# A change to a kernel

A Trainium2 kernel in raw Bass. Each change is traced through the code before it is run; then its result is given, and at the end why.

## The inputs

From the reference program:

~~~python
D_MODEL = 1024
BATCH = 1
SEQ = 512
DEPTH = 1
GRID_W = 64
CTX_LEN = 256
MIX_WIDTH = D_MODEL
RWKV_WIDTH = MIX_WIDTH // 2
HEAD_SIZE = 64
RWKV_HEADS = RWKV_WIDTH // HEAD_SIZE
FNET_WIDTH = MIX_WIDTH - RWKV_WIDTH
FNET_GROUPS = 8
FNET_GROUP_W = FNET_WIDTH // FNET_GROUPS
DECAY_LORA = 64
ICLR_LORA = 64
GATE_LORA = 128
N_DIR = 2
SHIFT_WIDTH = 3 * RWKV_WIDTH + N_DIR * (DECAY_LORA + ICLR_LORA + GATE_LORA)
IN_WIDTH = SHIFT_WIDTH + FNET_WIDTH
N_EXPERTS = 32
TOP_K = 4
D_FF = D_MODEL
SWIGLU_LIMIT = 7.0
SWIGLU_ALPHA = 1.702
EXPERT_BLOCK = 128
DEEPNORM_ALPHA = (2.0 * DEPTH) ** 0.25
DEEPNORM_BETA = (8.0 * DEPTH) ** -0.25
LN_EPS = 1e-5
GN_EPS = 64e-5
DEPTH_2 = 2
HEAD_DIM = 64
Q_BLOCK = 128
ROPE_THETA = 10000.0
EPS = 1e-6
NSA_HEADS = 8
NSA_KV_GROUPS = 2
NSA_CMP_LEN = 32
NSA_CMP_STRIDE = 16
NSA_CMP_HIDDEN = 128
NSA_SEL_LEN = 64
NSA_SEL_TOPK = 16
NSA_WINDOW = 512
FORCE_SCORE = 1e9
NSA_WIDTH = NSA_HEADS * HEAD_DIM
NSA_KV_WIDTH = NSA_KV_GROUPS * HEAD_DIM
def setup_inputs(seed=0):
    out = dict(first_inputs(seed))
    for name, value in second_inputs(seed + 1).items():
        if name != "x":
            out[name + "_2"] = value
    return out
def setup_inputs(seed=0):
    import zlib
    import numpy as np
    out = dict(_drawn_inputs(seed))
    spreads = {}
    factors = {'c_ctx': 2.88,
     'b_ada': 3.591,
     'w2_decay': 8.0,
     'a0': 3.39,
     'a2_iclr': 3.948,
     'r_k': 7.457,
     'k_k': 5.135,
     'k_a': 5.708,
     'gn_g': 8.0,
     'gn_b': 8.0,
     'b_fno': 8.0,
     'b_router': 8.0,
     'b1': 8.0,
     'b2': 8.0,
     'norm_g_2': 3.075,
     'mem_norm_g_2': 8.0,
     'nsa_q_norm_2': 8.0,
     'nsa_k_norm_2': 8.0,
     'cmp_pe_k_2': 8.0,
     'cmp_pe_v_2': 4.24,
     'fox_q_norm_2': 8.0,
     'fox_k_norm_2': 8.0,
     'mem_q_norm_2': 8.0,
     'mem_k_norm_2': 8.0}
    for name, (base, spread) in spreads.items():
        noise = np.random.default_rng([zlib.crc32(name.encode()), seed]).standard_normal(out[name].shape)
        drawn = base * np.exp(spread * noise) if base else spread * noise
        out[name] = __import__('jax').numpy.asarray(drawn.astype(out[name].dtype))
    for name, factor in factors.items():
        out[name] = (out[name] * factor).astype(out[name].dtype)
    return out
~~~

## The kernel

This version passes the check below. Parts that the changes do not touch are left out, as marked.

~~~python
from contextlib import ExitStack, contextmanager
import numpy as np
import concourse.bass as bass
from concourse import mybir
F32 = mybir.dt.float32
F32R = mybir.dt.float32r
I32 = mybir.dt.int32
U32 = mybir.dt.uint32
ALU = mybir.AluOpType
ACT = mybir.ActivationFunctionType
AX_X = mybir.AxisListType.X
P = 128
D = 1024
KD = D // P
SEQ = 512
CTX = 256
TT = SEQ // P
ALLT = SEQ + CTX
TA = ALLT // P
# ... lines 20 to 22 left out
HS = 64
SHIFT = 2048
FN = 512
E = 32
TOPK = 4
CH = 64
NCH = ALLT // CH
LATCH = SEQ // CH
# ... lines 31 to 38 left out
LAYERS = 2
# ... lines 40 to 42 left out
ROW_PLACE = ((0, 0), (0, 512), (0, 1024), (0, 1536), (0, 2048), (1, 0), (1, 288))
SILU_PIECES = ((1304, 1816), (3360, 3872), (4384, 4896))
NCMP = 31
RING = 20
# ... lines 47 to 50 left out
MAXB = 64
CTX_TILES = range(4, 14)
def constants():
    p = np.arange(P)[:, None]
    f = np.arange(P)[None, :]
    same = (p // CH) == (f // CH)
    small = {
        "ident": p == f,
        "upto": p <= f,
        "before": p < f,
        "ones": np.ones((P, P)),
        "iota": np.broadcast_to(f, (P, P)),
        "causal": np.where(f <= p, 0.0, NEG),
# ... lines 64 to 72 stand in the diff
    mixing = {
        "headones": same,
        "dirs": np.concatenate([lane < step, lane <= step, lane > step, lane >= step], 1),
        "restart": np.broadcast_to(np.arange(ALLT) % CH != 0, (P, ALLT)),
        "eye2": lane == step,
        "row0": np.broadcast_to(p % 32 == 0, (P, P)),
    }
    for b in (1, 2, 4, 8, 16, 32):
        pair = (lane // (2 * b)) == (step // (2 * b))
        low = pair & ((lane // b) % 2 == 1) & ((step // b) % 2 == 0)
# ... lines 83 to 109 left out
    def pack(tables):
        at, where, parts = 0, {}, []
# ... lines 112 to 128 left out
def stage(nc, *names):
    keep = ExitStack()
    sems = [keep.enter_context(nc.semaphore(f"{n}_{LEFT['turn']}")) for n in names]
# ... lines 132 to 143 left out
def bc(ap, axis, n):
    ap = ap.unsqueeze(axis)
    shape = list(ap.shape)
    shape[axis] = n
    return ap.to_broadcast(shape)
def turn(nc, bank, ident, groups):
    with stage(nc, "turned", "evac_v", "evac_a") as (block, turned, evac_v, evac_a):
# ... lines 151 to 161 left out
        def copies(eng, g):
            dst = groups[g][1]
            return dst, bank[g % 4][0:dst.shape[0], 0:dst.size() // dst.shape[0]]
        @block.vector
        def _(dve):
            for g in range(0, len(groups), 2):
                dve.wait_ge(turned, g + 1)
                dst, src = copies(dve, g)
                dve.tensor_copy(dst, src if dst.ndim == 2 else src.rearrange("p (a b) -> p a b", a=dst.shape[1])).then_inc(evac_v, 1)
        @block.scalar
        def _(act):
            for g in range(1, len(groups), 2):
                act.wait_ge(turned, g + 1)
                dst, src = copies(act, g)
                act.activation(dst, src if dst.ndim == 2 else src.rearrange("p (a b) -> p a b", a=dst.shape[1]), ACT.Copy).then_inc(evac_a, 1)
def front(nc, A, ps, T, Q, ring, first_weights, H, spill):
    S = T["s"]
    nq = 4
    ada_names = [f"ada_in{i}" for i in range(len(ring))]
    with stage(nc, *ada_names, "lat_in", "ctx_in", "tab_in", "col_in", "ln_in", "c_in", "w_first", "sig_ready", "wide_ready", "prod", "part_out",
               "cols", "mapped", "sel_ready", "var_ready", "root_ready", "scaled", "turned", "turned_out", "normed", "spilled", "hi_done", "lo_done",
               "dve_step", "pool_step") as sems:
# ... lines 184 to 188 left out
        mv = Q["stats"][:, 0:2 * TA].rearrange("p (t s) -> p t s", s=2)
# ... lines 190 to 280 left out
            dve.tensor_reduce(Q["sel"][:, :], S("ident").rearrange("p (j q) -> p q j", q=32)[:, 0:2, :], AX_X, ALU.add).then_inc(sel_ready, 1)
# ... lines 282 to 286 left out
                dve.tensor_tensor(x[:, t, :], x[:, t, :], Q["bias"][:, :], ALU.add).then_inc(normed, 1)
# ... lines 288 to 307 left out
            def strips(n):
                pe.wait_ge(ada_in[n], 16)
                for k in range(KD):
                    j = k % 4
                    last = pe.matmul(ps[32 * j:32 * j + 32, n, :], T["cpad"][:, k, :], ring[n][:, k, :], start=(k < 4), stop=(k >= 4))
                last.then_inc(prod, 1)
            def turn_rows(g):
                t, h = groups[g]
                pe.wait_ge(scaled, t + 1)
                if g >= 3:
                    pe.wait_ge(turned_out, g - 2)
                for i in range(4):
                    at = (4 * h + i) * P
                    last = pe.transpose(ps[:, T_BANKS[g % 3], i * P:(i + 1) * P], x[:, t, at:at + P], S("ident"))
                last.then_inc(turned, 1)
# ... lines 323 to 364 left out
        mu_in, mu_ready, lat, ctx, padded, kept, dve_step, padded_used, shift_done, squashed, w_hi, w_lo, wf_zeroed, tab_in, par_in, mix_in = sems[1 + nb:]
# ... lines 366 to 493 left out
    for part in range(2):
# ... lines 495 to 497 left out
        mm = pe.matmul(ps[:, bank, m * 256:(m + 1) * 256], rows[:, k, m * P:(m + 1) * P], weights[:, k, :, :].rearrange("p s d -> p (s d)"),
                       start=(k == 0), stop=(k == KD - 1))
    return mm
def keep_head(sp, kvrows, made, l, c, kept):
    for part in range(2):
        sp.dma_start(kvrows[l, part].rearrange("(m p) (h d) -> p m h d", p=P, h=4)[:, :, c, :], made[:, :, part * P:(part + 1) * P]).then_inc(kept, 16)
def rwkv_prepare(nc, A, ps, T, W, c, memt, kvrows, kv1_in):
    S = T["s"]
# ... lines 506 to 536 left out
            def turn_rows(g):
                src, _, ts = groups[g]
                if g >= 4:
                    pe.wait_ge(turned_out, g - 3)
                for i, t in enumerate(range(ts.start, ts.stop)):
                    last = pe.transpose(ps[:, T_BANKS[g % 4], i * P:(i + 1) * P], src(t), S("ident"))
                last.then_inc(turned, 1)
# ... lines 544 to 643 left out
                dve.scalar_tensor_tensor(out=W["arow"][:, d, 0:2 * TT, 1, :], in0=chunked[0], scalar=par[:, 4 + d:5 + d],
                                         in1=chunked[1], op0=ALU.mult, op1=ALU.mult).then_inc(rk_ready, 1)
# ... lines 646 to 659 left out
                dve.tensor_tensor(W["kt"][:, d, :], W["kd"][:, d, :], W["lw"][:, d, :], ALU.mult).then_inc(rows_ready, 1)
# ... lines 661 to 676 left out
    S = T["s"]
# ... lines 678 to 684 left out
    halves = [slice(0, HS), slice(HS, P)]
# ... lines 686 to 951 left out
    S = T["s"]
    order = [[LATCH + i for i in range(NCH - LATCH)] + list(range(LATCH)),
             [NCH - 1 - i for i in range(NCH - LATCH)] + [LATCH - 1 - i for i in range(LATCH)]]
    halves = [slice(0, HS), slice(HS, P)]
# ... lines 956 to 1002 left out
                pool.tensor_tensor(W["part"][0:1, q, :], W["part"][0:1, q, :], W["adab"][:, q * 512:(q + 1) * 512], ALU.add).then_inc(part_full, 1)
# ... lines 1004 to 1103 left out
def fourier(nc, A, ps, T, B, Y, memt):
    F = T["b"]
    halves = SEQ // 2
    with stage(nc, "folded", "folded_out", "chan", "chan_out", "pos", "pos_out", "mem_in", "mg_in", "mt", "mt_out", "mean_in", "root", "memt_kept",
# ... lines 1108 to 1143 left out
        def _(pe):
# ... lines 1145 to 1158 left out
            def turn_rows(g):
                for k in range(2):
                    for m in range(2):
                        at = (2 * g + k) * P
                        last = pe.transpose(ps[:, 2 + g % 2, (2 * k + m) * P:(2 * k + m + 1) * P], Y["mem"][:, m, at:at + P], T["s"]("ident"))
                last.then_inc(mt, 1)
# ... lines 1165 to 1192 left out
def mix_out(nc, A, ps, T, spill, H, K, N, kvrows, mods, mods_kept):
    S = T["s"]
    with stage(nc, "w_in0", "w_in1", "w_in2", "w_in3", "x_in", "gate_in", "mod_in", "row_hi", "row_lo", "hi_done", "lo_done", "prod", "dve_step", "pool_step",
               "kv_in", "kv_mean", "kv_root") as sems:
        block, w_in, (x_in, gate_in, mod_in, row_hi, row_lo, hi_done, lo_done, prod, dve_step, pool_step, kv_in, kv_mean, kv_root) = sems[0], sems[1:5], sems[5:]
# ... lines 1198 to 1219 left out
            done(pool.tensor_tensor(N["both"][:, :], N["bias"][:, :], N["scale"][:, :], ALU.mult))
            done(pool.tensor_tensor(N["shift"][:, :], N["shift"][:, :], N["both"][:, :], ALU.add))
            done(pool.tensor_tensor(N["scale"][:, :], N["scale"][:, :], N["gain"][:, :], ALU.mult))
# ... lines 1223 to 1239 left out
        def _(act):
# ... lines 1241 to 1246 left out
            act.activation(N["kr"][:, :], N["kr"][:, :], ACT.Sqrt).then_inc(kv_root, 1)
        @block.vector
        def _(dve):
            done = Chain(dve, dve_step)
            for j in range(4):
                at = slice(2 * j, 2 * j + 2)
                dve.wait_ge(row_hi, j + 1)
                dve.tensor_tensor(H["lo"][:, at, :], T["mixT"][:, at, :], H["hi"][:, at, :].bitcast(F32), ALU.subtract).then_inc(row_lo, 1)
            for q in range(4):
                dve.wait_ge(hi_done, q + 1)
                dve.tensor_tensor(K["lo"][q][:, :, :], K["raw"][q][:, :, :], K["hi"][q][:, :, :].bitcast(F32), ALU.subtract).then_inc(lo_done, 1)
            heads = N["kvr"][:, :, :].rearrange("p a (h s) -> p (a h) s", s=P)
            sq = N["hT"][:, 0:4, :].rearrange("p a (h s) -> p (a h) s", s=P)
            dve.wait_ge(kv_in, 32 * LAYERS)
# ... lines 1261 to 1266 left out
            for l in range(LAYERS):
                done(dve.tensor_tensor(heads[:, 8 * l:8 * l + 8, :], heads[:, 8 * l:8 * l + 8, :], bc(N["mkg"][:, l, :], 1, 8), ALU.mult))
            dve.wait_ge(gate_in, 16)
            dve.wait_ge(x_in, 16)
            for n in range(2):
                cut = slice(n * 512, (n + 1) * 512)
                for m in range(TT):
                    dve.wait_ge(prod, TT * n + m + 1)
# ... lines 1275 to 1292 stand in the diff
            sp.dma_start(R["br"][:, :], A["b_router"]).then_inc(in_, 16)
            for g in range(EARLY):
                sp.dma_start(M["raw"][:, (g + LATE_SLOTS) % RING, :, :], piece_source(A, g // 12, g % 12)).then_inc(raw_in[g], 16)
            for t in range(TT):
                sp.wait_ge(kept, t + 1)
                sp.dma_start(spill[:, t * D:(t + 1) * D], x[:, t, :]).then_inc(saved, 16)
            for g in range(EARLY, SPENT):
                if g == EARLY:
                    sp.wait_ge(kt, 2 * LAYERS)
                if g == EARLY + 1:
                    sp.wait_ge(saved, 16 * TT)
                if g == EARLY + 3:
                    sp.wait_ge(logit, 1)
                if g == EARLY + 6:
                    sp.wait_ge(h_ready, TT)
                sp.dma_start(M["raw"][:, (g + LATE_SLOTS) % RING, :, :], piece_source(A, g // 12, g % 12)).then_inc(raw_in[g], 16)
        @block.gpsimd
        def _(pool):
# ... lines 1311 to 1321 stand in the diff
                pe.wait_ge(h_ready, t + 1)
                if t >= 2:
                    pe.wait_ge(ht_out, t - 1)
# ... lines 1325 to 1335 stand in the diff
                    for m in range(2):
                        at = (2 * (i % 2) + j) * P
                        mm = pe.transpose(ps[:, 4 + i, (2 * j + m) * P:(2 * j + m + 1) * P], N["kvr"][:, 2 * (i // 2) + m, at:at + P], S("ident"))
                mm.then_inc(kt, 1)
            turn_rows(0)
# ... lines 1341 to 1395 stand in the diff
        def _(dve):
            done = Chain(dve, dve_step)
            for t in range(TT):
                done(dve.bn_aggr(mv[:, t, :], six[:, t, :, :]))
            dve.tensor_scalar(mv[:, :, 1], mv[:, :, 1], LN_EPS, None, ALU.add).then_inc(var_ready, 1)
            dve.wait_ge(root_ready, 1)
            done(dve.reciprocal(mv[:, :, 1], mv[:, :, 1]))
            dve.scalar_tensor_tensor(out=N["minus"][:, :], in0=mv[:, :, 0], scalar=-1.0, in1=mv[:, :, 1], op0=ALU.mult, op1=ALU.mult).then_inc(scaled, 1)
            for t in range(TT):
                dve.wait_ge(normed, t + 1)
# ... lines 1406 to 1417 stand in the diff
            dve.wait_ge(dve_step, done.n)
            done(dve.tensor_copy(R["i4f"][:, :, :], R["i8"][:, :, 0:TOPK]))
            eq = R["eq"][:, :, :].rearrange("p (t k) e -> p t k e", k=TOPK)
            by_expert = R["eq"][:, :, :].rearrange("p (t k) e -> p t e k", k=TOPK)
            part = R["part"][:, :, :].rearrange("p (t k) e -> p t k e", k=TOPK)
            part_by = R["part"][:, :, :].rearrange("p (t k) e -> p t e k", k=TOPK)
# ... lines 1424 to 1477 stand in the diff
    if s < 8:
        return w1[:, 2 * (s % 4):2 * (s % 4) + 2, (s // 4) * D:(s // 4 + 1) * D]
    return w2[:, 2 * (s - 8):2 * (s - 8) + 2, :]
def experts(nc, A, ps, T, R, M, raw_in, stored, cleared, gathered, rows_in, rows_out):
    S = T["s"]
    NP, NS, EU = 12, RING, RING // int(np.gcd(RING, 12))
    HT = 64
# ... lines 1485 to 1487 left out
    with stage(nc, "used", "indexed", "bias_in", "ready", "spread", "turned", "x_out", "summed", "biased", "mixed", "sig", "acted", "at", "at_out",
               "y_out", "written") as (
            block, used, indexed, bias_in, ready, spread, turned, x_out, summed, biased, mixed, sig, acted, at, at_out, y_out, written):
        def counter(eng, name, first=0):
            r = eng.alloc_register(name)
            eng.reg_mov(r, first)
            return r, lambda top=MAXB - 1: eng.snap(r, min_val=first, max_val=top)
# ... lines 1495 to 1499 left out
        def _(sp):
            r, now = counter(sp, "sp_blocks")
            def reload(e, j, count):
                sp.reg_add(r, r, blocks_of(sp, e))
                w = now(MAXB)
                for s in range(count):
                    slot, ahead = (NP * j + s) % NS, NS + s
# ... lines 1507 to 1509 left out
                    sp.dma_start(M["raw"][:, (slot + LATE_SLOTS) % RING, :, :], piece_source(A, source, ahead % NP)).then_inc(raw_in[slot], 16)
            sp.wait_ge(gathered, 16)
            for g in range(SPENT, NS):
                sp.dma_start(M["raw"][:, (g + LATE_SLOTS) % RING, :, :], piece_source(A, g // NP, g % NP)).then_inc(raw_in[g], 16)
# ... lines 1514 to 1517 left out
            for e in range(whole * EU, E):
                left = E * NP - NS - NP * e
                if left > 0:
                    reload(e, e % EU, min(NP, left))
        @block.gpsimd
        def _(pool):
            r, now = counter(pool, "pool_blocks")
            def gather(w):
# ... lines 1526 to 1534 stand in the diff
                first_bias = A["b1"][0, mine].rearrange("(p h n) -> h p n", p=2, h=2)
                for part in range(2):
                    pool.dma_start(M["biasrow"][32 * part:P:64, :].rearrange("h (p n) -> h p n", p=2), first_bias).then_inc(bias_in, 16)
                with pool.Fori(0, blocks_of(pool, e)) as _:
                    w = now(MAXB - 2)
                    gather(w + 1)
                    pool.reg_add(r, r, 1)
        @block.tensor
        def _(pe):
# ... lines 1544 to 1547 left out
            def turn_rows(w):
                pe.wait_ge(gathered, w * 16 + 16)
                for k in range(KD // 2):
                    mm = pe.transpose(ps[:, TURNED, k * P:(k + 1) * P], M["xrow"][:, k * P:(k + 1) * P], S("ident"))
                mm.then_inc(turned, 1)
            def expert(i, j):
                e = i * EU + j
                with pe.Fori(0, blocks_of(pe, e)) as _:
                    w = now()
                    def piece(s):
                        slot, turn_no = (NP * j + s) % NS, (NP * j + s) // NS
                        pe.wait_ge(raw_in[slot], i * (16 * EU * NP // NS) + (16 * turn_no + 16))
# ... lines 1560 to 1606 left out
        def _(act):
# ... lines 1608 to 1611 left out
            def rows_turned(w):
                act.wait_ge(turned, w + 2)
                act.activation(M["xT"][:, :, :].rearrange("p (b k) s -> p k b s", b=2), ps[:, TURNED, :].rearrange("p (k b s) -> p k b s", k=4, b=2), ACT.Copy).then_inc(x_out, 1)
# ... lines 1615 to 1617 left out
            with act.Fori(0, E) as e:
                with act.Fori(0, blocks_of(act, e)) as _:
# ... lines 1620 to 1623 left out
                    def act_out(p):
                        act.wait_ge(at, 2 * w + p + 1)
                        src = ps[:, ROWS_T, 2 * p * P:2 * (p + 1) * P].rearrange("p (i h s) -> p i h s", i=2, h=2)
                        dst = M["aT"][:, 4 * p:4 * p + 4, :].rearrange("p (h i) s -> p i h s", h=2)
# ... lines 1628 to 1642 left out
        def _(dve):
            r, now = counter(dve, "dve_blocks")
            dve.memset(M["biasrow"][:, :], 0.0).then_inc(spread, 1)
            with dve.Fori(0, E) as e:
# ... lines 1647 to 1650 left out
                with dve.Fori(0, blocks_of(dve, e)) as _:
                    w = now()
                    def swiglu(p):
                        dve.wait_ge(used, w * NP + NP + 4 * p + 4)
                        u, gl, li = M["gl"][:, p, :], M["gl"][:, p, 0:512:2], M["gl"][:, p, 1:512:2]
                        dve.tensor_tensor(u, ps[:, WIDE[p], :], M["bias"][:, p * 512:(p + 1) * 512], ALU.add).then_inc(summed, 1)
# ... lines 1657 to 1664 left out
                        dve.tensor_tensor(M["arow"][:, p, :], li, M["arow"][:, p, :], ALU.mult).then_inc(acted, 1)
# ... lines 1666 to 1669 left out
    S = T["s"]
# ... lines 1671 to 1698 left out
        mv = G["stats"][:, 0:2 * TT].rearrange("p (t s) -> p t s", s=2)
# ... lines 1700 to 1725 left out
                done(dve.tensor_tensor(x[:, t, :], x[:, t, :], G["bias"][:, :], ALU.add))
# ... lines 1727 to 1734 left out
    S = T["s"]
# ... lines 1736 to 1744 left out
    place = [(Z["za"], Z["zb"])[i][:, :, a:a + width[n]] for n, (i, a) in enumerate(ROW_PLACE)]
    normed = [(place[n][:, :, a:b].rearrange("p t (h s) -> p t h s", s=size), gains, size) for n, a, b, gains, size in (
        (0, 0, 512, [(0, 8, L["qg"][:, :])], HS), (1, 256, 512, [(0, 2, L["kg"][:, 1, :]), (2, 2, L["kg"][:, 2, :])], HS),
        (2, 0, 512, [(0, 8, L["fqg"][:, :])], HS), (3, 0, 512, [(0, 8, L["fkg"][:, :])], HS), (4, 0, 512, [(0, 4, L["mqg"][:, :])], P))]
    turned = [place[0].rearrange("p t (h s) -> p t h s", s=HS), place[1][:, :, 128:512].rearrange("p t (h s) -> p t h s", s=HS)]
    count = parts * len(pieces)
# ... lines 1751 to 1753 left out
        block, raw_in, rest = sems[0], sems[1:1 + nr], sems[1 + nr:]
        hi_done, lo_done, used, prod, prod_out, sig, silu_out, mean_in, root, dve_step = rest[:10]
        gain_in, rest_in, sums, row_mean, row_root, h_ready, h_turned, row_hi, row_lo = rest[10:]
# ... lines 1757 to 1946 left out
    S = T["s"]
# ... lines 1948 to 2122 left out
                    dve.tensor_tensor(Z["blk"][:, i, at, 0:NCMP], v[:, :, half:NCMP + half], bc(Z["peT"][:, i, at], 2, NCMP), ALU.add).then_inc(blk, 1)
# ... lines 2124 to 2176 left out
def attention(nc, ps, T, Z, units, outs, loads=(), moves=()):
    S = T["s"]
# ... lines 2179 to 2291 left out
    S = T["s"]
# ... lines 2293 to 2380 left out
    count = 3 * len(jobs)
    every = count + 4
# ... lines 2383 to 2387 left out
        block, raw_in, rest = sems[0], sems[1:1 + nr], sems[1 + nr:]
        (hi_done, lo_done, used, gates, branch, sg, mul, o_hi, o_lo, summed, u_turned, u_hi, u_lo, out_used, out_prod, out_added, dve_step) = rest
# ... lines 2390 to 2590 left out
def program(nc, A, out):
    spill = nc.dram_tensor("kept_rows", (P, 4096), F32).ap()
    mods = nc.dram_tensor("late_modulation", (1, 4096), F32).ap()
    rows_in = nc.dram_tensor("expert_in", (SEQ, D), F32).ap()
# ... lines 2595 to 2597 left out
    kmt = nc.dram_tensor("memory_k", (LAYERS, P, 4, CTX), F32).ap()
    with ExitStack() as top:
        def sb(ctx, name, shape, dt=F32):
            return ctx.enter_context(nc.sbuf_tensor(name, shape, dt))
        top.enter_context(nc.allow_non_contiguous_dma(reason="vectors of a few thousand elements, channel by partition"))
        psum = top.enter_context(nc.psum_tensor("ps", [P, 8, 512], F32))
        ps = psum[:, :, :]
        bank = [psum[:, i, :] for i in range(8)]
        T = {}
# ... lines 2607 to 2612 left out
        gathered = top.enter_context(nc.semaphore("rows_gathered"))
# ... lines 2614 to 2620 left out
        ident = T["s"]("ident")
        N = {"stats": sb(top, "stats1", [P, 96]), "minus": sb(top, "minus1", [P, TT])}
        at = RING_AT + (LATE_SLOTS + EARLY) * 8192
        for n, shape in {"kvr": [P, 2 * LAYERS, 512], "x1": [P, TT, D], "hT": [P, KD, SEQ], "gain": [P, D], "bias": [P, D], "scale": [P, D], "shift": [P, D]}.items():
            N[n] = nc.alloc_sbuf_tensor_at("mid_" + n, shape, F32, offset=at)
            at += 4 * int(np.prod(shape[1:]))
        with ExitStack() as mix:
# ... lines 2628 to 2631 left out
            with ExitStack() as mt:
# ... lines 2633 to 2641 left out
                with ExitStack() as ft:
# ... lines 2643 to 2651 left out
                    with ExitStack() as one:
# ... lines 2653 to 2659 left out
                        with ExitStack() as s:
                            Q = {n: sb(s, "fr_" + n, shape) for n, shape in {
# ... lines 2662 to 2725 left out
                mix_out(nc, A, ps, T, spill, H, K, N, kvrows, mods, mods_kept)
        x = sb(top, "x", [P, TT, D])
        raw_in = [top.enter_context(nc.semaphore(f"raw_in{i}")) for i in range(RING)]
        stored = top.enter_context(nc.semaphore("rows_stored"))
        with ExitStack() as route:
            T["g4"] = sb(route, "g4", [P, TT, TOPK])
            T["slot"] = sb(route, "row_slot", [P, TT * TOPK], U32)
            T["gT"] = sb(route, "gT", [E, SEQ])
# ... lines 2734 to 2752 stand in the diff
                    M["index"] = sb(s, "ex_index", [P, 1], U32)
                    experts(nc, A, ps, T, R, M, raw_in, stored, cleared, gathered, rows_in, rows_out)
            with ExitStack() as s:
                G = {n: sb(s, "c_" + n, shape) for n, shape in {"row": [P, TT * TOPK, D], "weight": [P, TT * TOPK, P], "gate": [P, D], "gain": [P, D], "bias": [P, D], "b2": [E, D],
                                                                "stats": [P, 96]}.items()}
                combine(nc, A, ps, T, x, G, spill, rows, rows_out, mods)
        T["mask"] = sb(top, "mask", [P, 2, P], F32R)
        T["headrow"] = sb(top, "headrow", [P, 8], F32R)
        with stage(nc, "copied") as (block, copied):
            @block.vector
            def _(dve):
                dve.tensor_copy(T["mask"][:, 0, :], ident).then_inc(copied, 1)
# ... lines 2765 to 2772 left out
        for sem in [gathered, kv0_in, kv1_in, ada_in, mods_kept, stored, cleared] + raw_in + rows:
            nc.gpsimd.sem_clear(sem)
        settle_stages(nc)
def layer(nc, A, ps, bank, T, x, l, sb, kvrows, kmt):
    S = T["s"]
    ident = S("ident")
    with ExitStack() as lay:
# ... lines 2780 to 2785 left out
        with ExitStack() as zs:
# ... lines 2787 to 2792 left out
            with ExitStack() as s:
                X = {n: sb(s, "in_" + n, shape) for n, shape in {"h": [P, TT, D], "ng": [P, D], "tmp": [P, D]}.items()}
# ... lines 2795 to 2813 left out
            kmT = late[:, 0:1024].rearrange("p (h t) -> p h t", h=4)
            vm = late[:, 1024:2048].rearrange("p (m n) -> p m n", m=2)
            halves = [a.rearrange("p a b -> p (a b)").rearrange("p (l h) -> p l h", h=P) for a in (oT[:, 0:4, :], Z["fkT"][:, :, :])]
# ... lines 2817 to 2856 left out
            with ExitStack() as nsa:
# ... lines 2858 to 2874 left out
                gates = Z["gate"][:, :, :].rearrange("p t (g r b) -> p t r b g", g=2, b=3)
# ... lines 2876 to 2924 left out
~~~

## The check

Each version is built for the chip and then run in the instruction-level simulator with its race detector on. The run must end, and the outputs must be finite and agree with the reference within bounds. A version can fail by a data race, a semaphore race, a deadlock, NaN or inf, wrong values, a read of memory that it has not written, or a refusal by the build. The simulator fills memory that was never written with NaN and refuses most reads of bytes that still belong to an earlier tile.

## Change 1, to the kernel above

~~~diff
--- before.py
+++ after.py
@@ -64,9 +64,9 @@
         "edges": np.broadcast_to(64.0 * np.arange(1, 9)[None, :], (P, 8)),
         "token": P * np.arange(TT)[None, :] + p,
         "headrow": (p % 32) == np.arange(8)[None, :],
-        "halves": (p // 64) == (f // 64),
         "eye32": (p % E) == np.arange(E)[None, :],
-        "tie": np.broadcast_to(np.arange(E)[None, :] / 64.0, (P, E)),
+        "tie": np.broadcast_to((np.arange(E) / 64.0 - 8192.0 * (np.arange(E) == 0) - 4096.0 * (np.arange(E) == 1))[None, :], (P, E)),
+        "tiecol": p / 64.0 - 8192.0 * (p == 0) - 4096.0 * (p == 1),
         "turn": np.broadcast_to(np.concatenate([[0, 1], 2 + (19 * np.arange(1, E - 1)) % (E - 2)])[None, :], (P, E)),
     }
     lane, step = p % CH, np.arange(CH)[None, :]
@@ -1275,18 +1275,20 @@
                     done(dve.tensor_tensor(N["gated"][:, m % 2, :], ps[:, 4 * n + m, :], N["g1"][:, cut], ALU.mult))
                     done(dve.scalar_tensor_tensor(out=x[:, m, cut], in0=x[:, m, cut], scalar=ALPHA, in1=N["gated"][:, m % 2, :], op0=ALU.mult, op1=ALU.add))
                     done(dve.bn_stats(six[:, m, n, :], x[:, m, cut]))
-def settle(nc, A, ps, T, R, M, N, spill, rows_in, raw_in, stored, kmt):
+def settle(nc, A, ps, T, R, M, N, spill, rows_in, raw_in, stored, kmt, gathered):
     S = T["s"]
     JK = TT * TOPK
+    STRIPS, SMALLS, COUNTS, LIST = 4, 5, 6, 7
     x, h = N["x1"], N["hrow"]
     mv = N["stats"][:, 0:2 * TT].rearrange("p (t s) -> p t s", s=2)
     six = N["stats"][:, 16:16 + 12 * TT].rearrange("p (t h s) -> p t h s", h=2, s=6)
+    number = S("token")[0:E, 0:1]
     with stage(nc, "var_ready", "root_ready", "scaled", "normed", "taken", "h_ready", "kept", "saved", "turned", "ht_out", "pool_step",
-               "in_", "logit", "logit_out", "top", "e4", "sel", "gated", "rank", "gt_turned", "gt_out", "listed", "list_prod", "dve_step",
-               "kt", "kt_out", "kt_saved") as (
+               "in_", "strip", "strip_out", "logit", "logit_out", "top", "e4", "sel", "gated", "counted", "rank", "gt_turned", "gt_out", "placed", "ordered",
+               "begun", "firsts", "listed", "list_prod", "list_out", "dve_step", "kt", "kt_out", "kt_saved") as (
             block, var_ready, root_ready, scaled, normed, taken, h_ready, kept, saved, turned, ht_out, pool_step,
-            in_, logit, logit_out, top, e4, sel, gated, rank, gt_turned, gt_out, listed, list_prod, dve_step,
-            kt, kt_out, kt_saved):
+            in_, strip, strip_out, logit, logit_out, top, e4, sel, gated, counted, rank, gt_turned, gt_out, placed, ordered,
+            begun, firsts, listed, list_prod, list_out, dve_step, kt, kt_out, kt_saved):
         @block.sync
         def _(sp):
             sp.dma_start(R["wr"][:, :, :], A["w_router"][0].rearrange("(k p) e -> p k e", p=P)).then_inc(in_, 16)
@@ -1311,11 +1313,14 @@
             done = Chain(pool, pool_step)
             done(pool.memset(M["none"][:, :], 0))
             done(pool.memset(M["yrow"][:, :], 0.0))
-            pool.wait_ge(h_ready, TT)
             for t in range(TT):
+                pool.wait_ge(h_ready, t + 1)
                 done(pool.tensor_tensor(x[:, t, :], x[:, t, :], N["gain"][:, :], ALU.mult))
                 pool.tensor_tensor(x[:, t, :], x[:, t, :], N["bias"][:, :], ALU.add).then_inc(kept, 1)
                 pool.wait_ge(kept, t + 1)
+            pool.wait_ge(stored, 16 * TT)
+            pool.wait_ge(list_out, 2)
+            pool.indirect_dma_start(M["xrow"][:, :], None, rows_in.rearrange("t (h d) -> (t h) d", h=2), bass.IndirectOffsetOnAxis(ap=R["list"][:, 0:1], axis=0)).then_inc(gathered, 16)
         @block.tensor
         def _(pe):
             def turn_rows(t):
@@ -1325,11 +1330,17 @@
                 for k in range(KD):
                     mm = pe.transpose(ps[:, 2 * (t % 2) + k // 4, (k % 4) * P:(k % 4) * P + P], h[:, t, k * P:(k + 1) * P], S("ident"))
                 mm.then_inc(turned, 1)
+            def strips(t):
+                pe.wait_ge(ht_out, t + 1)
+                for k in range(KD):
+                    s = k % 4
+                    mm = pe.matmul(ps[E * s:E * s + E, STRIPS, t * P:(t + 1) * P], R["wr"][:, k, :], N["hT"][:, k, t * P:(t + 1) * P],
+                                   start=(k < 4), stop=(k >= 4))
+                mm.then_inc(strip, 1)
             def logits(t):
-                pe.wait_ge(ht_out, t + 1)
-                o = ps[:, 4, t * E:(t + 1) * E]
-                for k in range(KD):
-                    pe.matmul(o, N["hT"][:, k, t * P:(t + 1) * P], R["wr"][:, k, :], start=(k == 0), stop=False)
+                pe.wait_ge(strip_out, t + 1)
+                o = ps[:, SMALLS, t * E:(t + 1) * E]
+                pe.matmul(o, R["strip"][:, t * P:(t + 1) * P], S("eye32"), start=True, stop=False)
                 return pe.matmul(o, T["onerow"][:, :], R["br"][:, :], start=False, stop=True)
             for i in range(2 * LAYERS):
                 for j in range(2):
@@ -1341,55 +1352,77 @@
             turn_rows(1)
             pe.wait_ge(in_, 32)
             pe.wait_ge(kt_out, 2 * LAYERS)
+            strips(0)
+            turn_rows(2)
+            strips(1)
             logits(0)
-            turn_rows(2)
+            turn_rows(3)
+            strips(2)
             logits(1)
-            turn_rows(3)
+            strips(3)
             logits(2)
             logits(3).then_inc(logit, 1)
             pe.wait_ge(sel, 1)
+            for tt in range(TT):
+                pe.matmul(ps[0:E, COUNTS, E:E + 1], R["sel"][:, tt, :], S("ones")[:, 0:1], start=(tt == 0), stop=(tt == TT - 1))
+            for tt in range(TT):
+                last = pe.matmul(ps[:, COUNTS, 0:E], S("ones"), R["sel"][:, tt, :], start=(tt == 0), stop=(tt == TT - 1))
+            last.then_inc(counted, 1)
             every = R["sel"][:, :, :].rearrange("p t e -> p (t e)")
-            pe.matmul(ps[:, 5, 0:TT * E], S("before"), every, start=True, stop=False)
+            mm = pe.matmul(ps[:, COUNTS, P:P + TT * E], S("before"), every, start=True, stop=False)
             for t2 in range(TT - 1):
                 later = TT - 1 - t2
-                pe.matmul(ps[:, 5, (t2 + 1) * E:TT * E].rearrange("p (t e) -> p t e", e=E), S("ones"), bc(R["sel"][:, t2, :], 1, later),
-                          start=False, stop=(t2 == TT - 2))
-            for tt in range(TT):
-                last = pe.matmul(ps[:, 5, P:P + E], S("ones"), R["sel"][:, tt, :], start=(tt == 0), stop=(tt == TT - 1))
-            last.then_inc(rank, 1)
+                mm = pe.matmul(ps[:, COUNTS, P + (t2 + 1) * E:P + TT * E].rearrange("p (t e) -> p t e", e=E), S("ones"), bc(R["sel"][:, t2, :], 1, later),
+                               start=False, stop=(t2 == TT - 2))
+            mm.then_inc(rank, 1)
+            pe.wait_ge(placed, 1)
+            pe.matmul(ps[:, SMALLS, P:P + E], R["blocks"][0:E, :].to_broadcast([E, P]), R["place"][0:E, :], start=True, stop=True)
+            pe.matmul(ps[:, SMALLS, P + E:P + 2 * E], number.to_broadcast([E, P]), R["place"][0:E, :], start=True, stop=True).then_inc(ordered, 1)
+            pe.wait_ge(begun, 1)
+            pe.matmul(ps[:, SMALLS, P + 2 * E:P + 3 * E], R["first"][0:E, :].to_broadcast([E, P]), S("eye32")[0:E, :], start=True, stop=True).then_inc(firsts, 1)
+            pe.wait_ge(listed, 2)
+            for j in range(JK):
+                last = pe.matmul(ps[0:64, LIST, 0:MAXB], R["who"][:, j, :], R["where"][:, j, :], start=(j == 0), stop=(j == JK - 1))
+            last.then_inc(list_prod, 1)
             pe.wait_ge(gated, 1)
             for tt in range(TT):
-                last = pe.transpose(ps[0:E, 6, tt * P:(tt + 1) * P], R["gates"][:, tt, :], S("ident"))
+                last = pe.transpose(ps[0:E, 0, tt * P:(tt + 1) * P], R["gates"][:, tt, :], S("ident"))
             last.then_inc(gt_turned, 1)
-            pe.wait_ge(listed, 1)
-            for j in range(JK):
-                for lanes in (slice(0, 64), slice(64, P)):
-                    last = pe.matmul(ps[lanes, 7, 0:MAXB], R["who"][:, j, :], R["where"][:, j, :], start=(j == 0), stop=(j == JK - 1))
-            last.then_inc(list_prod, 1)
         @block.scalar
         def _(act):
-            act.wait_ge(var_ready, 1)
-            act.activation(mv[:, :, 1], mv[:, :, 1], ACT.Sqrt).then_inc(root_ready, 1)
-            for i in range(2 * LAYERS):
-                act.wait_ge(kt, i + 1)
-                act.activation(N["kmT"][:, i * 512:(i + 1) * 512], ps[:, 4 + i, :], ACT.Copy).then_inc(kt_out, 1)
-            act.wait_ge(scaled, 1)
-            for t in range(TT):
-                act.activation(x[:, t, :], x[:, t, :], ACT.Identity, scale=mv[:, t, 1:2], bias=N["minus"][:, t:t + 1]).then_inc(normed, 1)
-            for t in range(TT):
+            def rows_turned(t):
                 act.wait_ge(turned, t + 1)
                 act.activation(N["hT"][:, :, t * P:(t + 1) * P], ps[:, 2 * (t % 2):2 * (t % 2) + 2, :].rearrange("p b (k s) -> p (b k) s", s=P),
                                ACT.Copy).then_inc(ht_out, 1)
                 act.dma_start(rows_in[t * P:(t + 1) * P, :], h[:, t, :]).then_inc(stored, 16)
+            def strips_out(t):
+                act.wait_ge(strip, t + 1)
+                act.activation(R["strip"][:, t * P:(t + 1) * P], ps[:, STRIPS, t * P:(t + 1) * P], ACT.Copy).then_inc(strip_out, 1)
+            act.wait_ge(var_ready, 1)
+            act.activation(mv[:, :, 1], mv[:, :, 1], ACT.Sqrt).then_inc(root_ready, 1)
+            act.wait_ge(scaled, 1)
+            for t in range(TT):
+                act.activation(x[:, t, :], x[:, t, :], ACT.Identity, scale=mv[:, t, 1:2], bias=N["minus"][:, t:t + 1]).then_inc(normed, 1)
+            for i in range(2 * LAYERS):
+                act.wait_ge(kt, i + 1)
+                act.activation(N["kmT"][:, i * 512:(i + 1) * 512], ps[:, 4 + i, :], ACT.Copy).then_inc(kt_out, 1)
+            rows_turned(0)
+            rows_turned(1)
+            strips_out(0)
+            rows_turned(2)
+            strips_out(1)
+            rows_turned(3)
+            strips_out(2)
+            strips_out(3)
+            act.wait_ge(logit, 1)
+            act.activation(R["lg"][:, :, :], ps[:, SMALLS, 0:TT * E].rearrange("p (t e) -> p t e", e=E), ACT.Copy).then_inc(logit_out, 1)
             act.wait_ge(kt_out, 2 * LAYERS)
             for l in range(LAYERS):
                 act.dma_start(kmt[l].rearrange("p h t -> p (h t)"), N["kmT"][:, l * 1024:(l + 1) * 1024]).then_inc(kt_saved, 16)
-            act.wait_ge(logit, 1)
-            act.activation(R["lg"][:, :, :], ps[:, 4, 0:TT * E].rearrange("p (t e) -> p t e", e=E), ACT.Copy).then_inc(logit_out, 1)
             act.wait_ge(top, 1)
             act.activation(T["g4"][:, :, :], T["g4"][:, :, :], ACT.Exp).then_inc(e4, 1)
             act.wait_ge(gt_turned, 1)
-            act.activation(T["gT"][:, :], ps[0:E, 6, :], ACT.Copy).then_inc(gt_out, 1)
+            act.activation(T["gT"][:, :], ps[0:E, 0, :], ACT.Copy).then_inc(gt_out, 1)
             act.wait_ge(gt_out, 1)
             act.wait_ge(kt_saved, 16 * LAYERS)
         @block.vector
@@ -1406,12 +1439,12 @@
                 dve.tensor_tensor(h[:, t, :], x[:, t, :], N["scale"][:, :], ALU.mult).then_inc(taken, 1)
                 dve.wait_ge(taken, t + 1)
                 dve.tensor_tensor(h[:, t, :], h[:, t, :], N["shift"][:, :], ALU.add).then_inc(h_ready, 1)
+            done(dve.memset(R["over"][0:E, 8:9], 1.0))
             dve.wait_ge(logit_out, 1)
             for tt in range(TT):
                 dve.max(R["m8"][:, tt, :], R["lg"][:, tt, :]).then_inc(dve_step, 1)
             done.n += TT
             dve.wait_ge(dve_step, done.n)
-            dve.tensor_tensor(T["g4"][:, :, :], R["m8"][:, :, 0:TOPK], bc(R["m8"][:, :, 0], 2, TOPK), ALU.subtract).then_inc(top, 1)
             for tt in range(TT):
                 dve.max_index(R["i8"][:, tt, :], R["m8"][:, tt, :], R["lg"][:, tt, :]).then_inc(dve_step, 1)
             done.n += TT
@@ -1424,54 +1457,54 @@
             i4 = R["i4f"][:, :, :].rearrange("p t k -> p (t k)")
             done(dve.tensor_tensor(R["eq"][:, :, :], bc(S("iota")[:, 0:E], 1, JK), bc(i4, 2, E), ALU.is_equal))
             dve.tensor_reduce(R["sel"][:, :, :], by_expert, AX_X, ALU.add).then_inc(sel, 1)
+            dve.tensor_tensor(T["g4"][:, :, :], R["m8"][:, :, 0:TOPK], bc(R["m8"][:, :, 0], 2, TOPK), ALU.subtract).then_inc(top, 1)
+            count, key = R["count"][0:E, :], R["key"][0:E, :]
+            across, place = R["across"][0:E, :], R["place"][0:E, :]
+            dve.wait_ge(counted, 1)
+            done(dve.tensor_copy(count, ps[0:E, COUNTS, E:E + 1]))
+            done(dve.tensor_tensor(key, count, S("tiecol")[0:E, :], ALU.add))
+            done(dve.tensor_tensor(across, ps[0:E, COUNTS, 0:E], S("tie")[0:E, :], ALU.add))
+            done(dve.tensor_scalar(across, across, key, None, ALU.is_lt))
+            done(dve.tensor_reduce(key, across, AX_X, ALU.add))
+            done(dve.tensor_scalar(place, S("turn")[0:E, :], key, None, ALU.is_equal))
+            done(dve.tensor_scalar(R["over"][0:E, 0:8], S("edges")[0:E, :], count, None, ALU.is_lt))
+            dve.tensor_reduce(R["blocks"][0:E, :], R["over"][0:E, :], AX_X, ALU.add).then_inc(placed, 1)
             dve.wait_ge(e4, 1)
             done(dve.tensor_reduce(R["sum4"][:, :], T["g4"][:, :, :], AX_X, ALU.add))
             done(dve.reciprocal(R["sum4"][:, :], R["sum4"][:, :]))
+            dve.wait_ge(ordered, 1)
+            done(dve.tensor_copy(R["nblk"][:, :], ps[:, SMALLS, P:P + E]))
+            done(dve.tensor_tensor_scan(R["start"][:, :], S("ones")[:, 0:E], R["nblk"][:, :], 0.0, ALU.mult, ALU.add))
+            done(dve.tensor_tensor(R["start"][:, :], R["start"][:, :], R["nblk"][:, :], ALU.subtract))
+            done(dve.tensor_tensor(across, place, R["start"][0:E, :], ALU.mult))
+            dve.tensor_reduce(R["first"][0:E, :], across, AX_X, ALU.add).then_inc(begun, 1)
             done(dve.tensor_tensor(T["g4"][:, :, :], T["g4"][:, :, :], bc(R["sum4"][:, :], 2, TOPK), ALU.mult))
+            dve.wait_ge(rank, 1)
+            done(dve.tensor_copy(R["place_of"][:, :, :], ps[:, COUNTS, P:P + TT * E].rearrange("p (t e) -> p t e", e=E)))
+            dve.wait_ge(firsts, 1)
+            done(dve.scalar_tensor_tensor(out=R["place_of"][:, :, :], in0=bc(ps[:, SMALLS, P + 2 * E:P + 3 * E], 1, TT), scalar=64.0, in1=R["place_of"][:, :, :],
+                                          op0=ALU.mult, op1=ALU.add))
+            done(dve.tensor_tensor(part, eq, bc(R["place_of"][:, :, :], 2, TOPK), ALU.mult))
+            done(dve.tensor_reduce(R["row"][:, :], R["part"][:, :, :], AX_X, ALU.add))
+            done(dve.tensor_copy(T["slot"][:, :], R["row"][:, :]))
+            dve.tensor_scalar(R["cut"][:, 0, :], T["slot"][:, :], 63, None, ALU.bitwise_and).then_inc(dve_step, 1)
+            dve.tensor_scalar(R["cut"][:, 1, :], T["slot"][:, :], 6, None, ALU.logical_shift_right).then_inc(dve_step, 1)
+            done.n += 2
+            dve.wait_ge(dve_step, done.n)
+            done(dve.tensor_copy(R["cutf"][:, :, :], R["cut"][:, :, :]))
+            done(dve.tensor_tensor(R["who"][:, :, :], bc(S("iota")[:, 0:64], 1, JK), bc(R["cutf"][:, 0, :], 2, 64), ALU.is_equal))
+            who = R["who"][:, :, :].rearrange("p (t k) s -> p t (k s)", k=TOPK)
+            dve.tensor_tensor(who, who, bc(S("token"), 2, TOPK * 64), ALU.mult).then_inc(listed, 1)
+            dve.tensor_tensor(R["where"][:, :, :], bc(S("iota")[:, 0:MAXB], 1, JK), bc(R["cutf"][:, 1, :], 2, MAXB), ALU.is_equal).then_inc(listed, 1)
             g4 = T["g4"][:, :, :].rearrange("p t k -> p (t k)")
             done(dve.tensor_tensor(R["part"][:, :, :], R["eq"][:, :, :], bc(g4, 2, E), ALU.mult))
             dve.tensor_reduce(R["gates"][:, :, :], part_by, AX_X, ALU.add).then_inc(gated, 1)
-            dve.wait_ge(gated, 1)
-            dve.wait_ge(rank, 1)
-            rk = ps[:, 5, 0:TT * E].rearrange("p (t e) -> p t e", e=E)
-            cnt = ps[:, 5, P:P + E]
-            done(dve.tensor_tensor(R["over"][:, :, :], bc(cnt, 2, 8), bc(S("edges"), 1, E), ALU.is_gt))
-            done(dve.tensor_reduce(R["nblk"][:, :], R["over"][:, :, :], AX_X, ALU.add))
-            done(dve.tensor_scalar(R["nblk"][:, :], R["nblk"][:, :], 1.0, None, ALU.add))
-            place, pairs, key = R["place"][:, :, :], R["pairs"][:, :, :], R["key"][:, :]
-            done(dve.tensor_tensor(key, cnt, S("tie"), ALU.add))
-            done(dve.memset(key[:, 0:1], -2.0))
-            done(dve.memset(key[:, 1:2], -1.0))
-            done(dve.tensor_tensor(pairs, bc(key, 2, E), bc(key, 1, E), ALU.is_gt))
-            done(dve.tensor_reduce(key, pairs, AX_X, ALU.add))
-            done(dve.tensor_tensor(place, bc(S("turn"), 2, E), bc(key, 1, E), ALU.is_equal))
-            done(dve.tensor_tensor(pairs, place, bc(R["nblk"][:, :], 1, E), ALU.mult))
-            done(dve.tensor_reduce(R["nblk"][:, :], pairs, AX_X, ALU.add))
-            done(dve.tensor_tensor_scan(key, S("ones")[:, 0:E], R["nblk"][:, :], 0.0, ALU.mult, ALU.add))
-            done(dve.tensor_tensor(key, key, R["nblk"][:, :], ALU.subtract))
-            done(dve.tensor_tensor(pairs, place.rearrange("p j e -> p e j"), bc(key, 1, E), ALU.mult))
-            done(dve.tensor_reduce(R["first"][:, :], pairs, AX_X, ALU.add))
-            def chosen(dst, per_token_expert):
-                done(dve.tensor_tensor(part, eq, per_token_expert, ALU.mult))
-                done(dve.tensor_reduce(dst, R["part"][:, :, :], AX_X, ALU.add))
-            chosen(R["rank"][:, :], bc(rk, 2, TOPK))
-            chosen(R["blk"][:, :], bc(bc(R["first"][:, :], 1, TOPK), 1, TT))
-            done(dve.scalar_tensor_tensor(out=R["row"][:, :], in0=R["blk"][:, :], scalar=64.0, in1=R["rank"][:, :], op0=ALU.mult, op1=ALU.add))
-            done(dve.tensor_copy(T["slot"][:, :], R["row"][:, :]))
-            done(dve.tensor_tensor(R["over"][:, 0:JK, :], bc(R["rank"][:, :], 2, 8), bc(S("edges"), 1, JK), ALU.is_ge))
-            done(dve.tensor_reduce(R["low"][:, :], R["over"][:, 0:JK, :], AX_X, ALU.add))
-            done(dve.tensor_tensor(R["blk"][:, :], R["blk"][:, :], R["low"][:, :], ALU.add))
-            done(dve.scalar_tensor_tensor(out=R["low"][:, :], in0=R["low"][:, :], scalar=-64.0, in1=R["rank"][:, :], op0=ALU.mult, op1=ALU.add))
-            done(dve.tensor_tensor(R["who"][:, :, :], bc(S("iota")[:, 0:64], 1, JK), bc(R["low"][:, :], 2, 64), ALU.is_equal))
-            who = R["who"][:, :, :].rearrange("p (t k) s -> p t (k s)", k=TOPK)
-            done(dve.tensor_tensor(who, who, bc(S("token"), 2, TOPK * 64), ALU.mult))
-            dve.tensor_tensor(R["where"][:, :, :], bc(S("iota")[:, 0:MAXB], 1, JK), bc(R["blk"][:, :], 2, MAXB), ALU.is_equal).then_inc(listed, 1)
             done(dve.tensor_copy(R["nblki"][:, :], R["nblk"][:, :]))
-            done(dve.tensor_tensor(pairs, place, bc(S("iota")[:, 0:E], 1, E), ALU.mult))
-            done(dve.tensor_reduce(key, pairs, AX_X, ALU.add))
-            done(dve.tensor_copy(R["order"][:, :], key))
+            done(dve.tensor_copy(R["order"][:, :], ps[:, SMALLS, P + E:P + 2 * E]))
             dve.wait_ge(list_prod, 1)
-            done(dve.tensor_scalar(R["list"][:, :], ps[:, 7, 0:MAXB], 2.0, S("halves")[:, 64:65], ALU.mult, ALU.add))
+            dve.tensor_scalar(R["list"][0:64, :], ps[0:64, LIST, 0:MAXB], 2.0, None, ALU.mult).then_inc(list_out, 1)
+            dve.tensor_scalar(R["list"][64:P, :], ps[0:64, LIST, 0:MAXB], 2.0, 1.0, ALU.mult, ALU.add).then_inc(list_out, 1)
+            dve.wait_ge(list_out, 2)
 def piece_source(A, e, s):
     w1 = A["w1"][0, e].rearrange("(k p) n -> p k n", p=P)
     w2 = A["w2"][0, e].rearrange("(k p) n -> p k n", p=P)
@@ -1526,9 +1559,8 @@
                 pool.wait_ge(turned, w + 1)
                 pool.tensor_tensor(M["index"][:, :], R["list"][:, bass.ds(w, 1)], M["none"][:, :], ALU.add).then_inc(indexed, 1)
                 pool.wait_ge(stored, 16 * TT)
-                pool.wait_ge(indexed, w + 1)
+                pool.wait_ge(indexed, w)
                 pool.indirect_dma_start(M["xrow"][:, :], None, rows_in.rearrange("t (h d) -> (t h) d", h=2), bass.IndirectOffsetOnAxis(ap=M["index"][:, :], axis=0)).then_inc(gathered, 16)
-            gather(0)
             with pool.Fori(0, E) as e:
                 mine = expert_at(pool, e)
                 pool.wait_ge(spread, e + 1)
@@ -2734,19 +2766,22 @@
             with ExitStack() as moe:
                 R = {"nblki": sb(moe, "nblki", [P, E], I32), "order": sb(moe, "order", [P, E], I32), "list": sb(moe, "list", [P, MAXB], U32)}
                 M = {"raw": nc.alloc_sbuf_tensor_at("raw", [P, RING, 2, D], F32, offset=RING_AT), "bias": sb(moe, "ex_bias", [P, D]),
-                     "none": sb(moe, "ex_none", [P, 1], U32), "yrow": sb(moe, "ex_yrow", [P, 512])}
+                     "none": sb(moe, "ex_none", [P, 1], U32), "yrow": sb(moe, "ex_yrow", [P, 512]),
+                     "xrow": sb(moe, "ex_xrow", [P, 512])}
                 with ExitStack() as s:
                     N["hrow"] = x
                     N["kmT"] = sb(s, "st_kmT", [P, LAYERS * 1024])
                     for n, shape in {"wr": [P, KD, E], "br": [1, E], "lg": [P, TT, E], "m8": [P, TT, 8], "i4f": [P, TT, TOPK], "sum4": [P, TT],
-                                     "sel": [P, TT, E], "gates": [P, TT, E], "eq": [P, TT * TOPK, E], "part": [P, TT * TOPK, E],
-                                     "where": [P, TT * TOPK, MAXB], "first": [P, E], "key": [P, E], "place": [P, E, E], "pairs": [P, E, E], "row": [P, TT * TOPK], "rank": [P, TT * TOPK], "blk": [P, TT * TOPK], "low": [P, TT * TOPK], "over": [P, E, 8], "nblk": [P, E],
-                                     "who": [P, TT * TOPK, 64]}.items():
+                                     "sel": [P, TT, E], "gates": [P, TT, E], "eq": [P, TT * TOPK, E], "part": [P, TT * TOPK, E], "strip": [P, SEQ],
+                                     "where": [P, TT * TOPK, MAXB], "who": [P, TT * TOPK, 64], "first": [P, 1], "key": [P, 1], "count": [P, 1], "blocks": [P, 1],
+                                     "across": [P, E], "place": [P, E], "over": [P, 9], "nblk": [P, E], "start": [P, E], "place_of": [P, TT, E],
+                                     "row": [P, TT * TOPK], "cutf": [P, 2, TT * TOPK]}.items():
                         R[n] = sb(s, "rt_" + n, shape)
+                    R["cut"] = sb(s, "rt_cut", [P, 2, TT * TOPK], U32)
                     R["i8"] = sb(s, "rt_i8", [P, TT, 8], U32)
-                    settle(nc, A, ps, T, R, M, N, spill, rows_in, raw_in, stored, kmt)
+                    settle(nc, A, ps, T, R, M, N, spill, rows_in, raw_in, stored, kmt, gathered)
                 with ExitStack() as s:
-                    for n, shape in {"arow": [P, 2, 256], "gl": [P, 2, 512], "xrow": [P, 512], "xT": [P, KD, 64], "aT": [P, KD, 64]}.items():
+                    for n, shape in {"arow": [P, 2, 256], "gl": [P, 2, 512], "xT": [P, KD, 64], "aT": [P, KD, 64]}.items():
                         M[n] = sb(s, "ex_" + n, shape)
                     M["biasrow"] = sb(s, "ex_biasrow", [P, D])
                     M["one"] = sb(s, "ex_one", [P, 1])
~~~

### Trace

1. Hunks in order.
- Constants: `halves` removed, `tie` biased for experts 0 and 1, `tiecol` [P,1] added.
- `settle`: takes `gathered`; banks STRIPS=4, SMALLS=5, COUNTS=6, LIST=7; new semaphores `strip`, `strip_out`, `counted`, `placed`, `ordered`, `begun`, `firsts`, `list_out`.
- Pool: waits `h_ready` per tile; first gather into `M["xrow"]` moves here.
- PE: `strips(t)` writes bank 4, `logits` bank 5, counts and ranks bank 6, small products bank 5, list bank 7 partitions 0:64, gate transposes bank 0.
- ACT: `strips_out` reads bank 4; `kmT` copies move after the normalisation; `lg` from bank 5.
- DVE: `over[0:E, 8:9]` memset, `top` moved, ordering rewritten on 32 partitions, `list` written in halves.
- `experts`: `indexed` wait becomes `w`; `gather(0)` removed.
- `program`: new R shapes, `cut` U32, `xrow` moves to the `moe` scope.

2. Bank 4, first touch. The `kt` transposes write `ps[:, 4 + i, ...]`, i = 0..3, and ACT copies them out. `pe.wait_ge(kt_out, 2 * LAYERS)` precedes `strips(0)`, so banks 4 to 7 are free by then.

3. Bank 4 in the loop: does PE write it while ACT reads it? PE order: strips(0), turn_rows(2), strips(1), logits(0), turn_rows(3), strips(2), logits(1), strips(3), logits(2), logits(3). ACT order: rows_turned(0), rows_turned(1), strips_out(0), rows_turned(2), strips_out(1), rows_turned(3), strips_out(2), strips_out(3).
- `strips(0)` waits `ht_out >= 1`, writes columns 0:128 on partitions 0:32, 32:64, 64:96, 96:128, and raises `strip` to 1.
- `strips_out(0)` waits `strip >= 1` and reads `ps[:, STRIPS, 0:128]`, all four quadrants.
- `turn_rows(2)` waits `h_ready >= 3` and `ht_out >= 1`; neither involves `strip_out`.
- `strips(1)` waits only `pe.wait_ge(ht_out, t + 1)`, that is 2, raised by rows_turned(1), the activation just before strips_out(0). It writes columns 128:256 of bank 4 on all four quadrants. The first wait on `strip_out >= 1` stands in `logits(0)`, after `strips(1)`.
- So nothing orders the matmuls of strips(1) against the read of strips_out(0).

4. Later trips. `strips(2)` follows logits(0) (`strip_out >= 1`) and waits `ht_out >= 3`, raised by rows_turned(2), which stands before strips_out(1) on ACT. It can therefore write columns 256:384 while strips_out(1) reads 128:256. `strips(3)` follows logits(1) (`strip_out >= 2`) and waits `ht_out >= 4`, from rows_turned(3), which precedes strips_out(2); strips_out(2) starts at once after it, as `strip >= 3` already holds, while PE is released by the same increment. The overlap repeats on each trip.

5. Do the disjoint columns save it? The Trainium skill, page "PSUM — Partial Sum Buffer", states that a TensorE write and a ScalarE read in one bank and quadrant collide even at different addresses, and that guarding must go by bank and quadrant. Both accesses cover all four quadrants of bank 4. This is a PSUM bank conflict, and the missing order is in the code on every schedule.

6. Accumulation flags of `strips`. k = 0..3 start on quadrants 0..3, k = 4..7 add on the same quadrants. A start clears bits only in the quadrant written, and earlier tiles' groups are finished, so their data stays. `logits` sums the four strips with `eye32` (`p % 32 == e`), then adds the bias; the values are right.

7. Bank 5. ACT reads `lg` after `logit`; PE returns only after `placed`, which follows `logit_out` through DVE. After `ordered`, DVE copies `nblk` through `done`, then raises `begun`; PE's `firsts` product waits `begun`. The DVE reads of columns 192:224 and of `order` follow `dve.wait_ge(firsts, 1)`, after which PE leaves bank 5 alone. Ordered, taking `Chain` to wait on each step; its body is left out.

8. Bank 6. PE raises `counted`, then with no wait issues `pe.matmul(ps[:, COUNTS, P:P + TT * E], S("before"), ...)` and three more, on all partitions. DVE at `counted >= 1` reads `ps[0:E, COUNTS, E:E + 1]` and `ps[0:E, COUNTS, 0:E]`, quadrant 0 of the same bank. `dve.wait_ge(rank, 1)` comes only later. The old code had one increment, `rank`, after every write to that bank. This is a second conflict of the same kind, later than step 3.

9. Banks 0 and 7. The gate transposes into bank 0 follow strips(3), which waited `ht_out >= 4`, so ACT's reads of banks 0 and 1 are complete. Bank 7 is read after `list_prod`; `listed >= 2` needs both the `who` and `where` increments.

10. Same-engine neighbours on DVE. `top` reads `m8`, waited earlier through `dve_step`. The `blocks` reduce reads `over` columns 0:8 and the memset column 8, both under `done`. `across` is overwritten after its reduce went through `done`. `nblk`, `start`, `first` each have a writer before the first read. `part` is rewritten after the `row` reduce passed `done`. The two `cut` writes are counted by `done.n += 2`.

11. Values. The key is count + e/64 with −8192 and −4096 for experts 0 and 1, exact in fp32. `across < key` counts the smaller keys, matching the old `is_gt`. `place[e, j] = (turn[j] == rank[e])`; the product with `blocks` gives `nblk[j]`, with `number` gives `order[j]`. The slot is 64·first + rank; `& 63` and `>> 6` equal the old `low` and `blk`. `list` holds 2·token and 2·token + 1 as before.

12. Legality. Each DVE instruction takes at most one PSUM input. `R["list"][64:P, :]` is written from PSUM partitions 0:64; the Trainium skill does not say that a single-input shift of the start partition is refused. The broadcast stationary operands `to_broadcast([E, P])` step zero along the free dimension, and the Trainium skill does not state a refusal for that either; both remain a small build risk. SBUF use shrinks as `place` and `pairs` drop from [P,32,32].

13. Gather. Pool's x update for tile t waits `h_ready >= t + 1`, which follows `taken`, the last DVE read of `x[:, t, :]`. The early gather waits `stored >= 64` and `list_out >= 2`. In `experts`, gather(1) is now the first to raise `indexed`, to 1, and waits `indexed >= 1`; gather(n) waits n. The counts agree. `xrow` lives in the `moe` scope across both stages, and `sp.wait_ge(gathered, 16)` is still met.

14. Weighing. A build refusal from step 12 would come first but rests on no printed rule. The conflict in bank 4, strips(1) against strips_out(0) and its repeats, is unordered on every schedule and is met first in the run; the bank 6 conflict of step 8 follows. No deadlock or wrong value turned up. The forecast is a data race in the form of a PSUM bank conflict.

Verdict before the run: it fails with a data race (chance of passing: 17 in 100).

### Result

The version failed with a data race.

~~~text
PsumBankConflict: PSUM bank conflict (core 0): PE WRITE(ps) and the earlier Activation READ(ps) both use PSUM bank 4, partitions 0-31, and nothing orders them: the earlier instruction is Activation instruction #450 and engine PE is only synchronized with Activation instructions through #448.
Prior Instruction I-8600 : ACT Activation wait:S[strip_0]>=1 out=[dt.float32@rt_strip_set:[[512, 128], [1, 128]]] in=[dt.float32@ps_set+2048:[[4096, 128], [1, 128]], 0, 1, 0] func=ActivationFunctionType.Copy  update:S[strip_out_0]++1
Current Instruction I-8488 :  PE Matmult wait:S[ht_out_0]>=2 out=[dt.float32@ps_set+2176:[[4096, 32], [1, 128]]] in=[dt.float32@mid_hT_51_set+128:[[4096, 128], [1, 128]], dt.float32@rt_wr_set:[[256, 128], [1, 32]]] start_tensor_calc=True stop_tensor_calc=False tile_size=(128, 32) tile_position=(0, 0) 
~~~

## Trying a fix

Steps 3 to 5 found it: the message's PE write is the first matmul of `strips(1)`, Activation #450 is `strips_out(0)`, and `ht_out>=2` reaches only #448. `strips` needs its own `strip_out` wait. Step 8's conflict needs the ranks outside bank 6; bank 7 is free then.

~~~diff
--- before.py
+++ after.py
@@ -1333,4 +1333,6 @@
             def strips(t):
                 pe.wait_ge(ht_out, t + 1)
+                if t >= 1:
+                    pe.wait_ge(strip_out, t)
                 for k in range(KD):
                     s = k % 4
@@ -1370,8 +1372,8 @@
             last.then_inc(counted, 1)
             every = R["sel"][:, :, :].rearrange("p t e -> p (t e)")
-            mm = pe.matmul(ps[:, COUNTS, P:P + TT * E], S("before"), every, start=True, stop=False)
+            mm = pe.matmul(ps[:, LIST, P:P + TT * E], S("before"), every, start=True, stop=False)
             for t2 in range(TT - 1):
                 later = TT - 1 - t2
-                mm = pe.matmul(ps[:, COUNTS, P + (t2 + 1) * E:P + TT * E].rearrange("p (t e) -> p t e", e=E), S("ones"), bc(R["sel"][:, t2, :], 1, later),
+                mm = pe.matmul(ps[:, LIST, P + (t2 + 1) * E:P + TT * E].rearrange("p (t e) -> p t e", e=E), S("ones"), bc(R["sel"][:, t2, :], 1, later),
                                start=False, stop=(t2 == TT - 2))
             mm.then_inc(rank, 1)
@@ -1481,5 +1483,5 @@
             done(dve.tensor_tensor(T["g4"][:, :, :], T["g4"][:, :, :], bc(R["sum4"][:, :], 2, TOPK), ALU.mult))
             dve.wait_ge(rank, 1)
-            done(dve.tensor_copy(R["place_of"][:, :, :], ps[:, COUNTS, P:P + TT * E].rearrange("p (t e) -> p t e", e=E)))
+            done(dve.tensor_copy(R["place_of"][:, :, :], ps[:, LIST, P:P + TT * E].rearrange("p (t e) -> p t e", e=E)))
             dve.wait_ge(firsts, 1)
             done(dve.scalar_tensor_tensor(out=R["place_of"][:, :, :], in0=bc(ps[:, SMALLS, P + 2 * E:P + 3 * E], 1, TT), scalar=64.0, in1=R["place_of"][:, :, :],
~~~

Each `strips(t)` now starts after `strips_out(t - 1)`, whose inputs PE has already produced, so no cycle arises. The rank products use bank 7 while DVE reads bank 6; the list products overwrite bank 7 only after `listed >= 2`, which follows the `place_of` copy through `done`. Columns and accumulation groups keep their order. The remaining risk is a later hidden fault, such as the early gather or the changed order of the router sums. Chance of passing: 77 in 100.

The patched version passed the check.

The run confirms the patch in build and simulator, though not on a chip: it cures the bank 4 fault. It gives up the overlap of `strips(t)` with the copy of the tile before. The bank 6 move was not tested alone. "Needs the ranks outside bank 6" is too strict: raising `counted` on the last rank matmul would order the two engines as well. "Each `strips(t)`" holds for t = 1 to 3. "overwrite bank 7" is too wide: the list products fill columns 0:64, the ranks 128:256. "through `done`" rests on the left-out body of `Chain`.

## Why change 1 failed

The rule is in the message and on the page that step 5 names: two engines in one bank and quadrant must be ordered, even at disjoint columns. The old `logits` also filled bank 4, but ACT read it only after `logit`, raised by the last matmul. On a chip, an overlap would raise a collision error and mostly give the reader wrong data, by that page.

The trace in hindsight. Step 3 decided it, and step 5 supplied the rule for disjoint columns. One clause of step 4 claims too much: `rows_turned(3)` waits only for `turn_rows(3)`, which precedes `strips(2)` on PE, so nothing ensures that `strip >= 3` already holds when it ends; `strips(3)` is still unordered against `strips_out(2)`. Step 8's conflict in bank 6 follows from the code, but its "that bank" is wrong: the old counts and ranks stood in bank 5, and bank 6 held the gate transposes. The build doubts of step 12, the `to_broadcast([E, P])` operands and the write to `R["list"][64:P, :]`, are settled for the build and simulator only, since the patched version keeps those lines. Steps 7 and 10 rested on the left-out body of `Chain`; step 7 said so.

To carry over. When a change pipelines matmuls and their copies through column slices of one PSUM bank, check that each later matmul is ordered after the previous copy, by its own wait or an earlier one on PE, or uses another bank or other quadrants. Disjoint columns in the same bank and quadrant give no protection.
